# A change to a kernel

A Trainium2 kernel in Tile. Each change is traced through the code before it is run; then its result is given, and at the end why.

## The inputs

From the reference program:

~~~python
D_MODEL = 1024
BATCH = 1
SEQ = 512
DEPTH = 2
N_MIXERS = 2
N_HEADS = 16
HEAD_DIM = D_MODEL // N_HEADS
Q_BLOCK = 128
SSM_GROUP = 16
N_GROUPS = D_MODEL // SSM_GROUP
STATE = 64
D_FF = ((8 * D_MODEL // 3 + 127) // 128) * 128
CONV_W = 3
N_ATTN = (DEPTH + 1) // 2
N_SSM = DEPTH // 2
EPS = 1e-6
DT_MIN = 1e-3
DT_MAX = 1e-1
kernel_name = "hybrid_stickbreak_s5_convffn_adaln"
_drawn_inputs = setup_inputs
def setup_inputs(seed: int = 0) -> dict:
    key = jax.random.key(seed)
    ks = iter(jax.random.split(key, 40))
    nrm = lambda shape, std: jax.random.normal(next(ks), shape, jnp.float32) * std
    D, G, P, H, F = D_MODEL, N_GROUPS, STATE, SSM_GROUP, D_FF
    n_idx = jnp.arange(P, dtype=jnp.float32)
    inp = {}
    inp["x"] = nrm((BATCH, SEQ, D), 1.0)
    inp["c"] = nrm((BATCH, D), 1.0)
    inp["norm_mix"] = 1.0 + nrm((DEPTH, D), 0.02)
    inp["norm_ffn"] = 1.0 + nrm((DEPTH, D), 0.02)
    inp["w_mod"] = nrm((DEPTH, D, 6 * D), 0.5 * D ** -0.5)
    inp["b_mod"] = nrm((DEPTH, 6 * D), 0.02)
    inp["w_qkv"] = nrm((N_ATTN, D, 3 * D), D ** -0.5)
    inp["w_o_attn"] = nrm((N_ATTN, D, D), D ** -0.5)
    inp["w_in_ssm"] = nrm((N_SSM, D, D), D ** -0.5)
    inp["a_re"] = -0.5 + nrm((N_SSM, G, P), 0.01)
    inp["a_im"] = math.pi * n_idx + nrm((N_SSM, G, P), 0.01)
    inp["log_dt"] = jax.random.uniform(next(ks), (N_SSM, G), jnp.float32,
                                       math.log(DT_MIN), math.log(DT_MAX))
    inp["b_re"] = nrm((N_SSM, G, P, H), (2 * H) ** -0.5)
    inp["b_im"] = nrm((N_SSM, G, P, H), (2 * H) ** -0.5)
    inp["c_re"] = nrm((N_SSM, G, H, P), (2 * P) ** -0.5 * 4.0)
    inp["c_im"] = nrm((N_SSM, G, H, P), (2 * P) ** -0.5 * 4.0)
    inp["d_skip"] = nrm((N_SSM, D), 1.0)
    inp["w_glu"] = nrm((N_SSM, D, D), D ** -0.5)
    inp["b_glu"] = nrm((N_SSM, D), 0.02)
    inp["w_o_ssm"] = nrm((N_SSM, D, D), D ** -0.5)
    inp["w_up"] = nrm((DEPTH, D, 2 * F), D ** -0.5)
    inp["conv_w"] = nrm((DEPTH, CONV_W, 2 * F), CONV_W ** -0.5)
    inp["conv_b"] = nrm((DEPTH, 2 * F), 0.02)
    inp["w_down"] = nrm((DEPTH, F, D), F ** -0.5)
    inp["norm_out"] = 1.0 + nrm((D,), 0.02)
    inp["w_fin"] = nrm((D, 2 * D), 0.5 * D ** -0.5)
    inp["b_fin"] = nrm((2 * D,), 0.02)
    return inp
def setup_inputs(seed=0):
    import zlib
    import numpy as np
    out = dict(_drawn_inputs(seed))
    spreads = {}
    factors = {'norm_mix': 8.0,
     'norm_ffn': 7.087,
     'a_re': 64.0,
     'b_im': 2.688,
     'c_im': 2.677,
     'b_glu': 64.0,
     'conv_b': 7.45,
     'norm_out': 8.333,
     'b_re': 2.978,
     'c_re': 2.949,
     'b_fin': 2.902}
    for name, (base, spread) in spreads.items():
        noise = np.random.default_rng([zlib.crc32(name.encode()), seed]).standard_normal(out[name].shape)
        drawn = base * np.exp(spread * noise) if base else spread * noise
        out[name] = __import__('jax').numpy.asarray(drawn.astype(out[name].dtype))
    for name, factor in factors.items():
        out[name] = (out[name] * factor).astype(out[name].dtype)
    return out
~~~

## The kernel

This version passes the check below. Parts that the changes do not touch are left out, as marked.

~~~python
import math
from contextlib import ExitStack, contextmanager
import concourse.bass as bass
import concourse.tile as tile
from concourse import mybir
F32 = mybir.dt.float32
F32R = mybir.dt.float32r
BF16 = mybir.dt.bfloat16
I32 = mybir.dt.int32
AF = mybir.ActivationFunctionType
ALU = mybir.AluOpType
PSUM = bass.MemoryType.PSUM
DRAM = bass.MemoryType.DRAM
P = 128
T = 512
D = 1024
KD = D // P
F = 2816
NF = F // P
NH = 16
HD = 64
NG = 64
NPAIR = NG // 2
CH = 8
NC = T // CH
EPS = 1e-6
NEG = -1.0e30
NW = 5
MIDK = 3
HEADK = 2
UV = 2
NGLU = 4
NU = 4
MIDN = 4
TAIL = 3
_COLS = [("c0", KD), ("norm_mix", 2 * KD), ("norm_ffn", 2 * KD), ("b_mod", 96), ("norm_out", KD),
         ("b_fin", 16), ("b_glu", KD), ("conv_w", 2 * 3 * 2 * NF), ("conv_b", 2 * 2 * NF),
         ("d_skip", KD), ("log_dt", NPAIR), ("a_re", NPAIR), ("a_im", NPAIR)]
_OFF = {}
_n = 0
for _k, _w in _COLS:
    _OFF[_k] = _n
    _n += _w
NSMALL = _n
def trunk(tc, I, out, tap=lambda *a: None):
    with ExitStack() as ctx:
        _trunk(ctx, tc, I, out, tap)
def _trunk(ctx, tc, I, out, tap):
    nc = tc.nc
    V, S, G, PE, SP = nc.vector, nc.scalar, nc.gpsimd, nc.tensor, nc.sync
    def pool(name, bufs=1, **kw):
        return ctx.enter_context(tc.tile_pool(name=name, bufs=bufs, **kw))
    cp = pool("const")
    wp = pool("wp")
# ... lines 55 to 57 left out
    mm = pool("mm", 6, space=PSUM)
    aux = pool("aux", 2, space=PSUM)
    dram = pool("dram", space=DRAM)
    def bank(p=None, name="ps"):
        p = p or mm
        return p.tile([P, 512], F32, tag="b", name=name)
    x = [xp.tile([P, T], F32, tag=f"x{k}", name=f"x{k}") for k in range(KD)]
    small = cp.tile([P, NSMALL], F32, tag="small", name="small")
    consts = cp.tile([P, 272], F32, tag="consts", name="consts")
    gctx = ExitStack()
    gvp = gctx.enter_context(tc.tile_pool(name="gemv", bufs=1, side="right"))
    cact = gvp.tile([P, D], F32, tag="cact", name="cact")
    junk = gvp.tile([P, D], BF16, tag="junk", name="junk")
    crow = wp.tile([P, D], F32, tag="wraw", bufs=3, name="crow")[0:1, :]
# ... lines 72 to 75 left out
    SP.dma_start(small, I["small"])
    ident = consts[:, 0:128]
    maskf = consts[:, 128:256]
    delta = consts[:, 256:272]
    ones = cp.tile([P, P], F32, tag="ones", name="ones")
    V.memset(ones, 1.0)
    epst = cp.tile([P, 1], F32, tag="epst", name="epst")
    V.memset(epst, EPS)
    identb = cp.tile([P, P], BF16, tag="identb", name="identb")
    maskb = cp.tile([P, P], BF16, tag="maskb", name="maskb")
    V.tensor_copy(identb, ident)
    V.tensor_copy(maskb, maskf)
    def sm(name, i=0, n=KD):
        o = _OFF[name] + i
        return small[:, o:o + n]
    def load_w(src, n=D, l_eng=None, name="w"):
        raw = wp.tile([P, D], F32, tag="wraw", bufs=3, name=name + "_r")
        wh = wp.tile([P, D], F32R, tag="wH", bufs=NW, name=name + "_h")
        wl = wp.tile([P, D], F32R, tag="wL", bufs=NW, name=name + "_l")
        SP.dma_start(raw[:, :n], src)
        S.activation(wh[:, :n], raw[:, :n], AF.Copy)
        (l_eng or V).tensor_tensor(wl[:, :n], raw[:, :n], wh[:, :n].bitcast(F32), ALU.subtract)
        return wh, wl
    def mm3(ps, lhs, rhs, start, stop, pinned=False):
        (ah, al), (bh, bl) = lhs, rhs
        ins = PE.matmul(ps, ah, bh, start=start, stop=False)
        if pinned:
            tc.keep_in_program_order(ins)
        PE.matmul(ps, ah, bl, start=False, stop=False)
        PE.matmul(ps, al, bh, start=False, stop=stop)
    def wk(w, k):
        return w[0][:, k * P:(k + 1) * P], w[1][:, k * P:(k + 1) * P]
    raw = cp.tile([P, 112], F32, tag="modraw", name="modraw")
    mod = cp.tile([P, 112], F32, tag="mod", name="mod")
    G.memset(raw, 0.0)
    def gemv_step(col, pinned=True, w=None):
        if w is None:
            w = gvp.tile([P, D], F32, tag="wg", bufs=2, name=f"wg{col}")
        SP.dma_start(w, I["w_modT"][col * P:(col + 1) * P, :])
        ins = V.scalar_tensor_tensor(junk, w, 1.0, cact, ALU.mult, ALU.mult, accum_out=raw[:, col:col + 1])
        if pinned:
            tc.keep_in_program_order(ins)
    def gemv_fin(col, n=KD):
        b = sm("b_mod", col, n) if col < 96 else sm("b_fin", col - 96, n)
        V.tensor_tensor(mod[:, col:col + n], raw[:, col:col + n], b, ALU.add)
    def mcol(l, v, j):
        return l * 48 + v * 8 + j
    bgq = []
    for l, v in [(0, 2), (0, 3), (0, 4), (0, 5)] + [(1, v) for v in range(6)] + [(2, 0), (2, 1)]:
        for j in range(KD):
            bgq.append((mcol(l, v, j), None))
        bgq.append((None, mcol(l, v, 0)))
    def bg(n):
        while n > 0 and bgq:
            c, f = bgq.pop(0)
            if c is None:
                gemv_fin(f)
            else:
                gemv_step(c)
                n -= 1
        if bgq and bgq[0][0] is None:
            gemv_fin(bgq.pop(0)[1])
    def scale_of(name, l, base):
        a = cp.tile([P, KD], F32, tag=f"A{name}{l}", name=f"A{name}{l}")
        V.scalar_tensor_tensor(a, mod[:, base:base + KD], 1.0, sm(name, l * KD), ALU.add, ALU.mult)
        return a
    HALF = (slice(0, T // 2), slice(T // 2, T))
    FULL = slice(0, T)
    def new_acc():
        return np_.tile([P, T], F32, tag="acc", bufs=1, name="acc")
    def acc_sq(acc, k, cr=FULL):
        if k == 0:
            S.activation(acc[:, cr], x[0][:, cr], AF.Square)
        else:
            sq = np_.tile([P, T], F32, tag="sq", bufs=2, name="sq")
            S.activation(sq[:, cr], x[k][:, cr], AF.Square)
            V.tensor_tensor(acc[:, cr], acc[:, cr], sq[:, cr], ALU.add)
    def rstd_new(acc):
        return dict(acc=acc, ps=bank(aux, "stat"), dg=np_.tile([P, T], F32, tag="dg", bufs=1, name="dg"), bc={})
    def pe_pin(ins):
        tc.keep_in_program_order(ins)
    def sqrt_table(acc):
        warm = np_.tile([P, 1], F32, tag="warm", bufs=1, name="warm")
        tc.keep_in_program_order(S.activation(warm, acc[:, 0:1], AF.Sqrt, scale=1.0 / D))
    def rstd_stat(R, cr, pinned=False):
        t0, t1 = cr.start // P, cr.stop // P
        ps, dg = R["ps"], R["dg"]
        for i in range(t0, t1):
            ins = PE.matmul(ps[:, i:i + 1], R["acc"][:, i * P:(i + 1) * P], ones[:, 0:1], start=True, stop=True)
            if pinned:
                pe_pin(ins)
        v, sd, y, t = (np_.tile([P, 4], F32, tag=g, bufs=2, name=g)[:, :t1 - t0] for g in ("nv", "nsd", "ny", "ntm"))
        S.activation(sd, ps[:, t0:t1], AF.Sqrt, bias=epst, scale=1.0 / D)
        V.tensor_scalar(v, ps[:, t0:t1], 1.0 / D, EPS, ALU.mult, ALU.add)
        V.reciprocal(y, sd)
# ... lines 171 to 173 left out
        for i in range(t0, t1):
            V.tensor_scalar(dg[:, i * P:(i + 1) * P], ident, y[:, i - t0:i - t0 + 1], None, ALU.mult)
    def rstd_bc(R, cr, pl, pinned=False):
        bc = bank(pl, "rbc")
        ins = PE.matmul(bc[:, cr], ones, R["dg"][:, cr], start=True, stop=True)
        if pinned:
            pe_pin(ins)
        R["bc"][cr.start] = bc
    def new_h():
        hh = [hp_.tile([P, T], F32R, tag=f"hH{k}", name=f"hH{k}") for k in range(KD)]
        hl = [hp_.tile([P, T], F32R, tag=f"hL{k}", name=f"hL{k}") for k in range(KD)]
        return hh, hl
    pin = {}
    def half_cols(ap, cr):
        return ap.rearrange("p (j c) -> p j c", j=CH)[:, :, cr.start // CH:cr.stop // CH]
    def norm_tile(h, k, bc, a, b, cr=FULL, perm=False):
        n = cr.stop - cr.start
        t = np_.tile([P, T], F32, tag="nt1", bufs=2, name="nt1")[:, :n]
        u = np_.tile([P, T], F32, tag="nt2", bufs=1, name="nt2")[:, :n]
# ... lines 193 to 195 left out
        hf = hh.bitcast(F32)
        src = t
        if perm:
            hh, hl = half_cols(h[0][k], cr), half_cols(h[1][k], cr)
            hf = hh.bitcast(F32)
            u = u.rearrange("p (j c) -> p j c", j=CH)
            src = t.rearrange("p (c j) -> p j c", j=CH)
        act = S.activation(hh, src, AF.Identity, bias=b[:, k:k + 1], scale=a[:, k:k + 1])
        eng = V if k < UV and cr.start == 0 else G
        pin["pool"] = eng.tensor_scalar(u, src, a[:, k:k + 1], b[:, k:k + 1], ALU.mult, ALU.add)
        dve = V.tensor_tensor(hl, u, hf, ALU.subtract)
        if first:
            pin["head"] = [act, pin["pool"], dve]
    @contextmanager
    def behind_head():
        with ExitStack() as st:
            for ins in pin["head"]:
                st.enter_context(tc.issue_after(ins.ins))
            yield
    def resid(mt, ps, gate, cr, acc2, perm):
        xs, pv = x[mt][:, cr], ps[:, cr]
        if perm:
            xs = xs.rearrange("p (c j) -> p j c", j=CH)
            pv = half_cols(ps, cr)
        V.scalar_tensor_tensor(xs, pv, gate, xs, ALU.mult, ALU.add)
        if acc2 is not None:
            acc_sq(acc2, mt, cr)
    def out_proj(wsrc, rhs, gcol, acc2, nm, tail=TAIL, perm=False, n=D, after=lambda: None):
        nk = len(rhs)
        whole = KD - (tail if acc2 is not None else 0)
        def cols(ap, cr):
            return half_cols(ap, cr) if perm and cr != FULL else ap[:, cr]
        def run(ps, w, cr, mid=None):
            for k in range(nk):
                mk = MIDK if nk > 6 else MIDN
                if mid and k == mk:
                    mid()
                mm3(cols(ps, cr), wk(w, k), (cols(rhs[k][0], cr), cols(rhs[k][1], cr)), k == 0, k == nk - 1, bool(mid) and k == mk)
        def gate(mt):
            return mod[:, gcol + mt:gcol + mt + 1]
        for mt in range(whole):
            w = load_w(wsrc(mt), n=n, name=f"{nm}{mt}")
            ps = bank(name=f"{nm}{mt}")
            run(ps, w, FULL)
            resid(mt, ps, gate(mt), FULL, acc2, perm)
            after()
        ws = [(mt, load_w(wsrc(mt), n=n, name=f"{nm}{mt}"), bank(name=f"{nm}{mt}")) for mt in range(whole, KD)]
        if acc2 is None:
            return None
        sqrt_table(acc2)
        R = rstd_new(acc2)
        ca, cb = HALF
        for mt, w, ps in ws:
            run(ps, w, ca)
            resid(mt, ps, gate(mt), ca, acc2, perm)
        rstd_stat(R, ca)
        for mt, w, ps in ws:
            run(ps, w, cb, mid=(lambda: rstd_bc(R, ca, aux, True)) if mt == KD - 1 else None)
            resid(mt, ps, gate(mt), cb, acc2, perm)
        return R
    def ffn(l, R, prep=None):
        b = mod[:, mcol(l, 3, 0):mcol(l, 3, 0) + KD]
        a = scale_of("norm_ffn", l, mcol(l, 4, 0))
        h = new_h()
        acc2 = new_acc()
        with ExitStack() as fc:
            fp = fc.enter_context(tc.tile_pool(name=f"ffn{l}", bufs=1, reuse_waits="tile"))
            def up_w(i, s):
                r = (l * 2 * NF + 2 * i + s) * P
                return load_w(I["w_up"][r:r + P, :], name=f"up{l}_{i}_{s}", l_eng=G if i < 2 else V), bank(name=f"up{l}_{i}_{s}")
            def conv(i, s, ps):
                mt = s * NF + i
                ca = fp.tile([P, T], F32, tag=f"ca{s}", bufs=2, name=f"ca{s}")
                cw = _OFF["conv_w"] + l * 3 * 2 * NF + mt
                cb = _OFF["conv_b"] + l * 2 * NF + mt
                tapw = [small[:, cw + q * 2 * NF:cw + q * 2 * NF + 1] for q in range(3)]
                S.activation(ca, ps, AF.Identity, bias=small[:, cb:cb + 1], scale=tapw[2])
                V.scalar_tensor_tensor(ca[:, 1:], ps[:, :T - 1], tapw[1], ca[:, 1:], ALU.mult, ALU.add)
                V.scalar_tensor_tensor(ca[:, 2:], ps[:, :T - 2], tapw[0], ca[:, 2:], ALU.mult, ALU.add)
                return ca
            def glu(i, j, cg, cv):
                S.activation(cg, cg, AF.Silu)
                m = fp.tile([P, T], F32, tag="gm", bufs=1, name="gm")
                V.tensor_tensor(m, cg, cv, ALU.mult)
                gh = fp.tile([P, T], F32R, tag=f"gH{j}", name=f"gH{i}")
                gl = fp.tile([P, T], F32R, tag=f"gL{j}", name=f"gL{i}")
                S.activation(gh, m, AF.Copy)
                V.tensor_tensor(gl, m, gh.bitcast(F32), ALU.subtract)
                return gh, gl
            i0 = 0
            step = None
            for gi, gn in enumerate((8, 8, 6)):
                gs = []
                i = i0
                if gi == 0:
                    hd = [(q, s) + up_w(q, s) for q in range(2) for s in range(2)]
                    for cr in HALF:
                        for k in range(KD):
                            if cr.start == 0 and k == 2:
                                rstd_stat(R, HALF[1], True)
                            if cr.start == 0 and k == 6:
                                rstd_bc(R, HALF[1], mm, True)
                            norm_tile(h, k, R["bc"][cr.start], a, b, cr)
                            for _, _, w, ps in hd:
                                mm3(ps[:, cr], wk(w, k), (h[0][k][:, cr], h[1][k][:, cr]), k == 0, k == KD - 1)
                    for q in range(2):
                        gs.append(glu(q, q, *(conv(q, s, hd[2 * q + s][3]) for s in range(2))))
                    i = 2
                    step = prep(fc) if prep else (lambda: None)
                for i in range(i, i0 + gn):
                    av = []
                    for s in range(2):
                        with behind_head() if i < 4 else ExitStack():
                            w, ps = up_w(i, s)
                        for k in range(KD):
                            mm3(ps, wk(w, k), (h[0][k], h[1][k]), k == 0, k == KD - 1)
                        av.append(conv(i, s, ps))
                    gs.append(glu(i, i - i0, *av))
                    bg(3)
                    step()
                def after():
                    bg(1)
                    step()
                R2 = out_proj(lambda mt: I["w_down"][(l * KD + mt) * P:(l * KD + mt + 1) * P, i0 * P:(i0 + gn) * P], gs, mcol(l, 5, 0),
                         acc2 if gi == 2 else None, f"dn{l}_{gi}_", tail=TAIL, n=gn * P, after=after)
                i0 += gn
            while step():
                pass
        return R2
    def attention(acc):
        with ExitStack() as ac:
            ap = ac.enter_context(tc.tile_pool(name="attn", bufs=1, reuse_waits="tile"))
            R = rstd_new(acc)
            rstd_stat(R, FULL)
            rstd_bc(R, FULL, aux)
            psb = R["bc"][0]
            rb = np_.tile([P, T], F32, tag="sq", bufs=2, name="rb")
            S.activation(rb, psb, AF.Copy)
            h = new_h()
            a = cp.tile([P, KD], F32, tag="Amix0", name="Amix0")
            vb = [bank(mm if i < 6 else aux, f"v{i}") for i in range(8)]
            wgs = ap.tile([P, 4, D], F32, tag="vn", name="wgs")
            for k in range(KD):
                gemv_step(mcol(0, 1, k), False, wgs[:, (2 * k) % 4, :])
                gemv_step(mcol(0, 0, k), k == 0, wgs[:, (2 * k + 1) % 4, :])
                gemv_fin(mcol(0, 1, k), 1)
                gemv_fin(mcol(0, 0, k), 1)
                V.scalar_tensor_tensor(a[:, k:k + 1], mod[:, mcol(0, 1, k):mcol(0, 1, k) + 1], 1.0, sm("norm_mix", k, 1), ALU.add, ALU.mult)
                norm_tile(h, k, rb if k > 1 else psb, a, mod[:, 0:KD])
                w = load_w(I["w_v"][k * P:(k + 1) * P, :], name=f"wv{k}", l_eng=G)
                for i in range(8):
                    nb, tt = divmod(i, 4)
                    mm3(vb[i], (h[0][k][:, tt * P:(tt + 1) * P], h[1][k][:, tt * P:(tt + 1) * P]),
                        (w[0][:, nb * 512:(nb + 1) * 512], w[1][:, nb * 512:(nb + 1) * 512]), k == 0, k == KD - 1)
            vn = ap.tile([P, 4, D], F32, tag="vn", name="vn")
            for i in range(8):
                nb, tt = divmod(i, 4)
                dst = vn[:, tt, nb * 512:(nb + 1) * 512]
                if i % 2:
                    V.tensor_copy(dst, vb[i])
                else:
                    S.activation(dst, vb[i], AF.Copy)
            tap("vn", vn)
            scale = HD ** -0.5
            oT = [None] * 8
            def proj(pr):
                r = []
                for s, nm in enumerate("qk"):
                    w = load_w(I["w_qk"][(2 * pr + s) * P:(2 * pr + s + 1) * P, :], name=f"w{nm}{pr}", l_eng=G if s else V)
                    ps = bank(name=f"{nm}{pr}")
                    for k in range(KD):
                        mm3(ps, wk(w, k), (h[0][k], h[1][k]), k == 0, k == KD - 1)
                    if s:
                        th, tl = (ap.tile([P, T], F32R, tag=g, bufs=2, name=f"{g}{pr}") for g in ("kH", "kL"))
                    else:
                        th, tl = (np_.tile([P, T], F32, tag=g, bufs=2, name=f"q_{g}{pr}").bitcast(F32R) for g in ("sq", "nt1"))
                    S.activation(th, ps, AF.Copy)
                    V.tensor_tensor(tl, ps, th.bitcast(F32), ALU.subtract)
                    r.append((th, tl))
                return r
            def att(pr, qT, kT):
                w = [[None] * 4 for _ in range(2)]
                for i in range(4):
                    n = (i + 1) * P
                    zs = []
                    for h2 in range(2):
                        r = slice(h2 * HD, (h2 + 1) * HD)
                        z = bank(aux, f"z{pr}_{i}_{h2}")
                        m = max(n, 2 * P)
                        for qp, kp in ((0, 0), (0, 1), (1, 0)):
                            PE.matmul(z[:, :m], qT[qp][r, i * P:(i + 1) * P], kT[kp][r, :m], start=qp + kp == 0, stop=False)
                        zs.append(z)
                    for h2 in range(2):
                        PE.matmul(zs[h2][:, i * P:n], identb, maskb, start=False, stop=True)
                    for h2 in range(2):
                        be = ap.tile([P, T], F32, tag="be", bufs=8, name="be")
                        om = ap.tile([P, T + 1], F32, tag="om", bufs=4, name="om")
                        S.activation(be[:, :n], zs[h2][:, :n], AF.Sigmoid, scale=scale)
                        S.activation(om[:, :n], zs[h2][:, :n], AF.Sigmoid, scale=-scale)
                        G.memset(om[:, n:n + 1], 1.0)
                        V.tensor_tensor_scan(om[:, :n][:, ::-1], om[:, :n][:, ::-1], om[:, :n][:, ::-1], 1.0, ALU.mult, ALU.bypass)
                        G.tensor_tensor(be[:, :n], be[:, :n], om[:, 1:n + 1], ALU.mult)
                        w[h2][i] = be
                wT = [[None] * 3 for _ in range(2)]
                for gi, js in enumerate(((0,), (1,), (2, 3))):
                    for h2 in range(2):
                        pt = bank(name=f"t{pr}_{h2}_{gi}")
                        c = 0
                        for j in js:
                            for i in range(j, 4):
                                PE.transpose(pt[:, c:c + P], w[h2][i][:, j * P:(j + 1) * P], ident)
                                c += P
                        t = ap.tile([P, T], F32, tag="wT", bufs=4, name="wT")
                        if h2:
                            V.tensor_copy(t[:, :c], pt[:, :c])
                        else:
                            S.activation(t[:, :c], pt[:, :c], AF.Copy)
                        wT[h2][gi] = t
                po = bank(name=f"o{pr}")
                for j in range(4):
                    for h2 in range(2):
                        src = wT[h2][min(j, 2)]
                        src = src[:, 256:384] if j == 3 else src[:, :T - j * P]
                        hd = (2 * pr + h2) * HD
                        PE.matmul(po[h2 * HD:(h2 + 1) * HD, j * P:], vn[:, j, hd:hd + HD], src, start=j == 0, stop=j == 3)
                o = ap.tile([P, T], F32, tag=f"o{pr}", name=f"oT{pr}")
                S.activation(o, po, AF.Copy)
                tap(f"o{pr}", o)
                oT[pr] = o
            qk = proj(0)
            for pr in range(8):
                nxt = proj(pr + 1) if pr < 7 else None
                att(pr, *qk)
                qk = nxt
                bg(3)
            oh, ol = new_h()
            for k in range(KD):
                S.activation(oh[k], oT[k], AF.Copy)
                V.tensor_tensor(ol[k], oT[k], oh[k].bitcast(F32), ALU.subtract)
            acc2 = new_acc()
            R = out_proj(lambda mt: I["w_oa"][mt * P:(mt + 1) * P, :], list(zip(oh, ol)), mcol(0, 2, 0), acc2, "wo")
        return R
    sB = dram.tile([8, P, 2, 512], F32, tag="sB", name="sB")
    sC = dram.tile([8, P, 2, 4 * 144], F32, tag="sC", name="sC")
    sT = dram.tile([8, P, 8, P], F32, tag="sT", name="sT")
    sR = dram.tile([8, P, 4, 256], F32, tag="sR", name="sR")
    def ssm_prep(fc):
        pp = fc.enter_context(tc.tile_pool(name="prep", bufs=1, reuse_waits="tile"))
        E = G
        def v32(tag, n=NPAIR, dt=F32, bufs=1):
            return pp.tile([P, n], dt, tag=tag, bufs=bufs, name=tag)
        def expo(dst, src, tg):
            xx, k, r, p = (v32(f"e{q}") for q in range(4))
            ki = v32("eki", dt=I32)
            MAGIC = 12582912.0
            V.tensor_scalar(xx, src, -87.0, 88.0, ALU.max, ALU.min)
            V.tensor_scalar(k, xx, 1.4426950408889634, MAGIC, ALU.mult, ALU.add)
            V.tensor_scalar(k, k, MAGIC, None, ALU.subtract)
# ... lines 454 to 462 left out
        def gen():
# ... lines 464 to 473 left out
            MAGIC = 12582912.0
# ... lines 475 to 478 left out
            V.scalar_tensor_tensor(r, k, -3.019916050561233e-07, r, ALU.mult, ALU.add)
            V.tensor_scalar(r, r, 3.1415925, -3.1415925, ALU.min, ALU.max)
            S.activation(si, r, AF.Sin)
            V.scalar_tensor_tensor(r, r, -1.0, r, ALU.mult, ALU.max)
            V.tensor_scalar(r, r, -1.0, math.pi / 2, ALU.mult, ALU.add)
            S.activation(co, r, AF.Sin)
            tmp, tmp2 = v32("c1"), v32("c2")
            def cmul(orr, oi, ar, ai, br, bi, t1, t2, e=E):
                e.tensor_tensor(t1, ar, br, ALU.mult)
                e.tensor_tensor(t2, ai, bi, ALU.mult)
                e.tensor_tensor(orr, t1, t2, ALU.subtract)
                e.tensor_tensor(t1, ar, bi, ALU.mult)
                e.tensor_tensor(t2, ai, br, ALU.mult)
                e.tensor_tensor(oi, t1, t2, ALU.add)
            pw = pp.tile([P, 2, 9, NPAIR], F32, tag="pw", name="pw")
# ... lines 494 to 500 left out
            er = pp.tile([P, 6, 2, NPAIR], F32, tag="er", name="er")
            def sq(d, sr, si_):
                cmul(d[:, 0, :], d[:, 1, :], sr, si_, sr, si_, tmp, tmp2)
# ... lines 504 to 528 left out
            pt_ = tc1.enter_context(tc.tile_pool(name="prept", bufs=1, reuse_waits="tile"))
            HP = NPAIR // 2
            for hb in range(2):
                ps_ = slice(hb * HP, (hb + 1) * HP)
                tb = pt_.tile([P, 2, HP, NC], F32, tag="tb", name="tb")
                tt = pt_.tile([P, 2, HP, 32], F32, tag="tt", name="tt")
                E.memset(tb[:, 0, :, 0:1], 1.0)
                E.memset(tb[:, 1, :, 0:1], 0.0)
                for q in range(6):
# ... lines 538 to 540 left out
                    if q > 3:
                        yield
                def put(slot, ap):
                    SP.dma_start(sR[hb * 4:(hb + 1) * 4, :, slot, :].rearrange("b p n -> p b n"), ap.rearrange("p (b q) c -> p b (q c)", b=4))
                put(0, tb[:, 0])
                put(1, tb[:, 1])
                ns = pt_.tile([P, HP, NC], F32, tag="rho", name="ns")
                E.tensor_scalar(ns, tb[:, 1], -1.0, 0.0, ALU.mult, ALU.add)
                put(2, ns)
                rho = pt_.tile([P, HP, NC], F32, tag="rho", name="rho")
# ... lines 551 to 556 left out
            pb = tc2.enter_context(tc.tile_pool(name="prepb", bufs=1, reuse_waits="tile"))
            kza = pb.tile([P, 2, 112 + P], F32, tag="kz", name="kz")
            E.memset(kza[:, :, :112], 0.0)
            pwb = pp.tile([P, 2, NPAIR, 8], F32, tag="pwb", name="pwb")
# ... lines 561 to 563 left out
            for bi in range(8):
                qs = slice(bi * 4, bi * 4 + 4)
                bc = pb.tile([P, 4, 4, 16], F32, tag="bc", bufs=1, name="bc")
                for q, nm in enumerate(("b_re", "b_im", "c_re", "c_im")):
                    SP.dma_start(bc[:, q, :, :].rearrange("p a b -> p (a b)"), I[nm][:, bi * 64:(bi + 1) * 64])
                def br(ap, n):
                    return ap.rearrange("p (q o) -> p q o", o=1).to_broadcast([P, 4, n])
                bb = pb.tile([P, 2, 4, 16], F32, tag="bb", bufs=2, name="bb")
                t1 = pb.tile([P, 4 * 144], F32, tag="t1", name="t1")
                t2 = pb.tile([P, 4 * 144], F32, tag="t2", name="t2")
                def v3(t, n):
                    return t[:, :4 * n].rearrange("p (q o) -> p q o", q=4)
                cmul(bb[:, 0], bb[:, 1], bc[:, 0], bc[:, 1], br(fr[:, qs], 16), br(fi[:, qs], 16), v3(t1, 16), v3(t2, 16))
                bl = pb.tile([P, 2, 4, 8, 16], F32, tag="bl", name="bl")
                cl = pb.tile([P, 2, 4, 9, 16], F32, tag="cl", name="cl")
                def v4(t, a):
                    return t[:, :4 * a * 16].rearrange("p (q a h) -> p q a h", q=4, a=a)
                def pv(ri):
                    return pwb[:, ri, qs, :].rearrange("p q (a o) -> p q a o", o=1).to_broadcast([P, 4, 8, 16])
                def bv(ri):
                    return bb[:, ri].rearrange("p q (o h) -> p q o h", o=1).to_broadcast([P, 4, 8, 16])
                cmul(bl[:, 0], bl[:, 1], bv(0), bv(1), pv(0), pv(1), v4(t1, 8), v4(t2, 8))
                yield
                def cpv(ri):
                    v = pw[:, ri, :, qs].rearrange("p a q -> p q a")
                    return v.rearrange("p q (a o) -> p q a o", o=1).to_broadcast([P, 4, 9, 16])
                def cv(ri):
                    return bc[:, 2 + ri].rearrange("p q (o h) -> p q o h", o=1).to_broadcast([P, 4, 9, 16])
# ... lines 592 to 600 left out
                bt = pb.tile([P, 2, 512], F32, tag="bt", name="bt")
                for ri in range(2):
                    pt = bank(aux, f"pt{bi}_{ri}")
                    for q in range(4):
                        PE.transpose(pt[:, q * P:(q + 1) * P], bl[:, ri, q].rearrange("p a h -> p (a h)"), ident)
                    S.activation(bt[:, ri, :], pt, AF.Copy)
                SP.dma_start(sB[bi].rearrange("p r n -> p (r n)"), bt.rearrange("p r n -> p (r n)"))
                yield
                bd = pb.tile([P, 2, 4, 32], F32, tag="bd", name="bd")
                E.memset(bd, 0.0)
                for g2 in range(2):
                    rr = slice(g2 * 64, g2 * 64 + 64)
                    E.tensor_copy(bd[rr, :, :, g2 * 16:g2 * 16 + 16], bb[rr])
                pk = bank(aux, f"pk{bi}")
                for ri in range(2):
                    for q in range(4):
                        PE.matmul(pk[q * 32:(q + 1) * 32, :P], bd[:, ri, q, :], cl[:, ri, q, 0:8, :].rearrange("p a h -> p (a h)"), start=ri == 0, stop=ri == 1)
                kz = kza[:, bi % 2, :]
                S.activation(kz[:, 112:], pk[:, :P], AF.Copy)
                V.scalar_tensor_tensor(kz[:, 112:128], delta, sm("d_skip", bi, 1), kz[:, 112:128], ALU.mult, ALU.add)
                for j in range(8):
# ... lines 622 to 626 left out
        def step():
            try:
                with tc.issue_after(pin["pool"].ins):
                    next(g)
                return True
            except StopIteration:
                return False
        return step
    sU = dram.tile([8, CH, P, NC], F32, tag="sU", name="sU")
    def ssm(R):
        b = mod[:, mcol(1, 0, 0):mcol(1, 0, 0) + KD]
        a = scale_of("norm_mix", 1, mcol(1, 1, 0))
        h = new_h()
        with ExitStack() as zc:
            zp = zc.enter_context(tc.tile_pool(name="ssz", bufs=1, reuse_waits="tile"))
            zf = [zp.tile([P, T], F32, tag=f"z{k}", name=f"z{k}") for k in range(KD)]
            with ExitStack() as sc:
                sp = sc.enter_context(tc.tile_pool(name="ssm", bufs=1, reuse_waits="tile"))
# ... lines 645 to 647 left out
                def tick(cost):
                    owed[0] += cost
                    if dense and owed[0] >= owed[1]:
                        owed[0] -= owed[1]
                        dense.pop(0)()
                def st_load(bi):
                    d = blk[bi]
                    d["B"] = sp.tile([P, 2, 512], F32, tag="pB", bufs=2, name="pB")
                    d["R"] = sp.tile([P, 4, 256], F32, tag="pR", bufs=2, name="pR")
                    d["T"] = sp.tile([P, 8, P], F32, tag="pT", bufs=2, name="pT")
                    d["C"] = sp.tile([P, 2, 4, 144], F32, tag="pC", bufs=2, name="pC")
                    SP.dma_start(d["B"].rearrange("p r n -> p (r n)"), sB[bi].rearrange("p r n -> p (r n)"))
                    SP.dma_start(d["R"].rearrange("p r n -> p (r n)"), sR[bi].rearrange("p r n -> p (r n)"))
                    SP.dma_start(d["T"].rearrange("p r n -> p (r n)"), sT[bi].rearrange("p r n -> p (r n)"))
                    SP.dma_start(d["C"].rearrange("p r q n -> p (r q n)"), sC[bi].rearrange("p r n -> p (r n)"))
                def u_out(bi, ps):
                    d = blk[bi]
                    ut = sp.tile([P, T], F32, tag="ut", bufs=2, name="ut")
                    S.activation(ut, ps, AF.Copy)
                    SP.dma_start(sU[bi].rearrange("j p c -> p j c"), ut.rearrange("p (j c) -> p j c", j=CH))
                    u = d["u"] = sp.tile([P, 8, NC], F32, tag="u", bufs=NU, name="u")
                    SP.dma_start(u.rearrange("p g c -> p (g c)"), sU[bi].rearrange("j (h g) c -> (j h) (g c)", g=8))
                def st_scan(bi):
                    d = blk[bi]
                    u = d["u"]
                    pv = bank(aux, name=f"pv{bi}")
                    for q in range(4):
                        for ri in range(2):
                            for g2 in range(2):
                                PE.matmul(pv[g2 * 64:g2 * 64 + 64, ri * 256 + q * 64:ri * 256 + q * 64 + 64],
                                          d["B"][:, ri, q * P + g2 * 64:q * P + g2 * 64 + 64], u[:, 2 * q + g2, :], start=True, stop=True)
                                tick(0.07)
                    R = d["R"]
                    v2 = pv.rearrange("p (r n) -> p r n", r=2)
                    cosb = R[:, 0:1, :].to_broadcast([P, 2, 256])
                    def tmp(tag):
                        return sp.tile([P, 2, 256], F32, tag=tag, name=tag)
# ... lines 685 to 693 left out
                    st = d["st"] = sp.tile([P, 2, 4, NC], F32, tag="st", bufs=2, name="st")
# ... lines 695 to 698 left out
                def st_out(bi):
# ... lines 700 to 713 left out
                    yn = d["yn"] = sp.tile([P, 8, 4, 16], F32, tag="yn", bufs=2, name="yn")
                    S.activation(yn.rearrange("p i q h -> p q i h"), py.rearrange("p (q i h) -> p q i h", q=4, i=8), AF.Copy)
                def st_tr(bi):
                    yn = blk[bi]["yn"]
                    pz = bank(aux, f"pz{bi}")
                    for i in range(8):
                        for g2 in range(2):
                            rr = slice(g2 * 64, g2 * 64 + 64)
                            PE.matmul(pz[rr, i * NC:(i + 1) * NC], yn[rr, i].rearrange("p q h -> p (q h)"), ident[rr, g2 * 64:g2 * 64 + 64], start=True, stop=True)
                            tick(0.07)
                    S.activation(zf[bi], pz, AF.Gelu_apprx_tanh)
                    tap(f"z{bi}", zf[bi])
                def u_w(bi):
                    return load_w(I["w_in"][bi * P:(bi + 1) * P, :], name=f"win{bi}", l_eng=G)
                def stage(s_, n_dense):
                    cost = 1.12 * (s_ < 8) + 2.9 * (0 <= s_ - 1 < 8) + 1.12 * (0 <= s_ - 2 < 8)
                    owed[0], owed[1] = 0.0, cost / max(1, n_dense)
                    if s_ < 8:
                        st_scan(s_)
                    if 0 <= s_ - 1 < 8:
                        st_out(s_ - 1)
                    if s_ + 1 < 8:
                        st_load(s_ + 1)
                    if 0 <= s_ - 2 < 8:
                        st_tr(s_ - 2)
                    flush()
                def flush():
                    while dense:
                        dense.pop(0)()
# ... lines 743 to 755 left out
                def u_units(bi):
                    with behind_head():
                        w = u_w(bi)
                    ps = bank(name=f"u{bi}")
                    def unit(k):
                        mm3(ps, wk(w, k), (h[0][k], h[1][k]), k == 0, k == KD - 1)
                        if k == KD - 1:
                            u_out(bi, ps)
                    dense.extend(lambda k=k: unit(k) for k in range(KD))
# ... lines 765 to 771 left out
                def glu_units(k):
                    w = load_w(I["w_gluk"][k * P:(k + 1) * P, :], n=NGLU * P, name=f"wglk{k}", l_eng=G)
                    S.activation(zh[0][k], zf[k], AF.Copy)
                    V.tensor_tensor(zh[1][k], zf[k], zh[0][k].bitcast(F32), ALU.subtract)
                    dense.extend(lambda mt=mt: mm3(gb[mt], wk(w, mt), (zh[0][k], zh[1][k]), k == 0, k == KD - 1) for mt in range(NGLU))
# ... lines 777 to 779 left out
            gp = zc.enter_context(tc.tile_pool(name="ssg", bufs=1, reuse_waits="tile"))
            gz = []
            for mt in range(KD):
# ... lines 783 to 789 left out
                sg = gp.tile([P, T], F32, tag="sg", bufs=2, name="sgl")
                S.activation(sg, ps, AF.Sigmoid, bias=sm("b_glu", mt, 1))
                V.tensor_tensor(sg, sg, zf[mt], ALU.mult)
                gh = gp.tile([P, T], F32R, tag=f"gzH{mt}", name=f"gzH{mt}")
                gl = gp.tile([P, T], F32R, tag=f"gzL{mt}", name=f"gzL{mt}")
# ... lines 795 to 798 left out
            R = out_proj(lambda mt: I["w_os"][mt * P:(mt + 1) * P, :], gz, mcol(1, 2, 0), acc2, "wos", perm=True)
# ... lines 800 to 807 left out
    R = attention(acc)
    for k in range(KD):
        tap(f"x1_{k}", x[k])
    R = ffn(0, R, prep=ssm_prep)
# ... lines 812 to 815 left out
    R = ssm(R)
    for k in range(KD):
        tap(f"x3_{k}", x[k])
    R = ffn(1, R)
    a = scale_of("norm_out", 0, mcol(2, 1, 0))
    b = mod[:, mcol(2, 0, 0):mcol(2, 0, 0) + KD]
    with tc.tile_pool(name="fin", bufs=1, reuse_waits="tile") as op:
        rstd_stat(R, HALF[1])
        rstd_bc(R, HALF[1], mm)
        for cr in HALF:
            for k in range(KD):
                t = op.tile([P, T // 2], F32, tag="t", bufs=4, name="ft")
                o = op.tile([P, T // 2], F32, tag="o", bufs=16, name="fo")
# ... lines 829 to 836 left out
    def pack(w):
        k, m = w.shape
        return w.reshape(k // P, P, m // P, P).transpose(2, 1, 0, 3).reshape(m, k)
    def vec(v):
        return v.reshape(-1, P).T
    def pairs(v):
        return v.reshape(NPAIR, 2 * 64).T
    def pairs16(v):
        return v.reshape(NPAIR, P, 16).transpose(1, 0, 2).reshape(P, NPAIR * 16)
    i = {k: np.asarray(v) for k, v in i.items()}
    g = np.arange(D).reshape(8, 4, 2, 16)
    perm = g.transpose(0, 2, 1, 3).reshape(D)
# ... lines 849 to 892 left out
def kernel(**inputs):
# ... lines 894 to 898 left out
    aps = {k: nc.dram_tensor(f"in_{k}_dram", arrays[f"in_{k}_dram"].shape, F32, kind="ExternalInput").ap()
           for k in (n[3:-5] for n in arrays)}
    out = nc.dram_tensor("out_0_dram", (D, T), F32, kind="ExternalOutput").ap()
# ... lines 902 to 907 left out
~~~

## The check

Each version is built for the chip and then run in the instruction-level simulator with its race detector on. The run must end, and the outputs must be finite and agree with the reference within bounds. A version can fail by a data race, a semaphore race, a deadlock, NaN or inf, wrong values, a read of memory that it has not written, or a refusal by the build. The simulator fills memory that was never written with NaN and refuses most reads of bytes that still belong to an earlier tile. Tile gives a tile its slot at its first write; tiles of one tag take their slots in the order in which the code first writes them, while other ready work may be reordered; a deadlock over slots is found when the kernel is built.

## Change 1, to the kernel above

~~~diff
--- before.py
+++ after.py
@@ -31,6 +31,8 @@
 UV = 2
 NGLU = 4
 NU = 4
+NPRE = 4
+NWT = 4
 MIDN = 4
 TAIL = 3
 _COLS = [("c0", KD), ("norm_mix", 2 * KD), ("norm_ffn", 2 * KD), ("b_mod", 96), ("norm_out", KD),
@@ -220,13 +222,13 @@
         V.scalar_tensor_tensor(xs, pv, gate, xs, ALU.mult, ALU.add)
         if acc2 is not None:
             acc_sq(acc2, mt, cr)
-    def out_proj(wsrc, rhs, gcol, acc2, nm, tail=TAIL, perm=False, n=D, after=lambda: None):
+    def out_proj(wsrc, rhs, gcol, acc2, nm, tail=TAIL, perm=False, n=D, after=lambda: None, part=()):
         nk = len(rhs)
         whole = KD - (tail if acc2 is not None else 0)
         def cols(ap, cr):
             return half_cols(ap, cr) if perm and cr != FULL else ap[:, cr]
-        def run(ps, w, cr, mid=None):
-            for k in range(nk):
+        def run(ps, w, cr, mid=None, k0=0):
+            for k in range(k0, nk):
                 mk = MIDK if nk > 6 else MIDN
                 if mid and k == mk:
                     mid()
@@ -234,9 +236,11 @@
         def gate(mt):
             return mod[:, gcol + mt:gcol + mt + 1]
         for mt in range(whole):
-            w = load_w(wsrc(mt), n=n, name=f"{nm}{mt}")
-            ps = bank(name=f"{nm}{mt}")
-            run(ps, w, FULL)
+            if mt < len(part):
+                w, ps, k0 = part[mt]
+            else:
+                w, ps, k0 = load_w(wsrc(mt), n=n, name=f"{nm}{mt}"), bank(name=f"{nm}{mt}"), 0
+            run(ps, w, FULL, k0=k0)
             resid(mt, ps, gate(mt), FULL, acc2, perm)
             after()
         ws = [(mt, load_w(wsrc(mt), n=n, name=f"{nm}{mt}"), bank(name=f"{nm}{mt}")) for mt in range(whole, KD)]
@@ -358,13 +362,15 @@
             tap("vn", vn)
             scale = HD ** -0.5
             oT = [None] * 8
+            qk = [None] * 8
+            wts = [None] * 8
             def proj(pr):
-                r = []
-                for s, nm in enumerate("qk"):
-                    w = load_w(I["w_qk"][(2 * pr + s) * P:(2 * pr + s + 1) * P, :], name=f"w{nm}{pr}", l_eng=G if s else V)
-                    ps = bank(name=f"{nm}{pr}")
-                    for k in range(KD):
-                        mm3(ps, wk(w, k), (h[0][k], h[1][k]), k == 0, k == KD - 1)
+                units, r = [], []
+                qk[pr] = r
+                def unit(s, w, ps, k):
+                    mm3(ps, wk(w, k), (h[0][k], h[1][k]), k == 0, k == KD - 1)
+                    if k < KD - 1:
+                        return
                     if s:
                         th, tl = (ap.tile([P, T], F32R, tag=g, bufs=2, name=f"{g}{pr}") for g in ("kH", "kL"))
                     else:
@@ -372,68 +378,114 @@
                     S.activation(th, ps, AF.Copy)
                     V.tensor_tensor(tl, ps, th.bitcast(F32), ALU.subtract)
                     r.append((th, tl))
-                return r
-            def att(pr, qT, kT):
-                w = [[None] * 4 for _ in range(2)]
-                for i in range(4):
-                    n = (i + 1) * P
-                    zs = []
+                for s, nm in enumerate("qk"):
+                    w = load_w(I["w_qk"][(2 * pr + s) * P:(2 * pr + s + 1) * P, :], name=f"w{nm}{pr}", l_eng=G if s else V)
+                    ps = bank(name=f"{nm}{pr}")
+                    units += [lambda s=s, w=w, ps=ps, k=k: unit(s, w, ps, k) for k in range(KD)]
+                return units
+            def z_row(pr, i):
+                qT, kT = qk[pr]
+                if i == 0:
+                    wts[pr] = [[None] * 4 for _ in range(2)]
+                n = (i + 1) * P
+                m = max(n, 2 * P)
+                zs = []
+                for h2 in range(2):
+                    r = slice(h2 * HD, (h2 + 1) * HD)
+                    z = bank(aux, f"z{pr}_{i}_{h2}")
+                    for qp, kp in ((0, 0), (0, 1), (1, 0)):
+                        PE.matmul(z[:, :m], qT[qp][r, i * P:(i + 1) * P], kT[kp][r, :m], start=qp + kp == 0, stop=False)
+                    zs.append(z)
+                for h2 in range(2):
+                    PE.matmul(zs[h2][:, i * P:n], identb, maskb, start=False, stop=True)
+                for h2 in range(2):
+                    be = ap.tile([P, T], F32, tag="be", bufs=8, name="be")
+                    om = ap.tile([P, T + 1], F32, tag="om", bufs=4, name="om")
+                    S.activation(be[:, :n], zs[h2][:, :n], AF.Sigmoid, scale=scale)
+                    S.activation(om[:, :n], zs[h2][:, :n], AF.Sigmoid, scale=-scale)
+                    G.memset(om[:, n:n + 1], 1.0)
+                    V.tensor_tensor_scan(om[:, :n][:, ::-1], om[:, :n][:, ::-1], om[:, :n][:, ::-1], 1.0, ALU.mult, ALU.bypass)
+                    G.tensor_tensor(be[:, :n], be[:, :n], om[:, 1:n + 1], ALU.mult)
+                    wts[pr][h2][i] = be
+            wT = {}
+            def t_grp(pr, gi):
+                js = ((0,), (1,), (2, 3))[gi]
+                for h2 in range(2):
+                    pt = bank(name=f"t{pr}_{h2}_{gi}")
+                    c = 0
+                    for j in js:
+                        for i in range(j, 4):
+                            PE.transpose(pt[:, c:c + P], wts[pr][h2][i][:, j * P:(j + 1) * P], ident)
+                            c += P
+                    t = ap.tile([P, T], F32, tag="wT", bufs=NWT, name="wT")
+                    if h2:
+                        V.tensor_copy(t[:, :c], pt[:, :c])
+                    else:
+                        S.activation(t[:, :c], pt[:, :c], AF.Copy)
+                    wT[pr, h2, gi] = t
+            po = {}
+            def av(pr, js):
+                if 0 in js:
+                    po[pr] = bank(name=f"o{pr}")
+                for j in js:
                     for h2 in range(2):
-                        r = slice(h2 * HD, (h2 + 1) * HD)
-                        z = bank(aux, f"z{pr}_{i}_{h2}")
-                        m = max(n, 2 * P)
-                        for qp, kp in ((0, 0), (0, 1), (1, 0)):
-                            PE.matmul(z[:, :m], qT[qp][r, i * P:(i + 1) * P], kT[kp][r, :m], start=qp + kp == 0, stop=False)
-                        zs.append(z)
-                    for h2 in range(2):
-                        PE.matmul(zs[h2][:, i * P:n], identb, maskb, start=False, stop=True)
-                    for h2 in range(2):
-                        be = ap.tile([P, T], F32, tag="be", bufs=8, name="be")
-                        om = ap.tile([P, T + 1], F32, tag="om", bufs=4, name="om")
-                        S.activation(be[:, :n], zs[h2][:, :n], AF.Sigmoid, scale=scale)
-                        S.activation(om[:, :n], zs[h2][:, :n], AF.Sigmoid, scale=-scale)
-                        G.memset(om[:, n:n + 1], 1.0)
-                        V.tensor_tensor_scan(om[:, :n][:, ::-1], om[:, :n][:, ::-1], om[:, :n][:, ::-1], 1.0, ALU.mult, ALU.bypass)
-                        G.tensor_tensor(be[:, :n], be[:, :n], om[:, 1:n + 1], ALU.mult)
-                        w[h2][i] = be
-                wT = [[None] * 3 for _ in range(2)]
-                for gi, js in enumerate(((0,), (1,), (2, 3))):
-                    for h2 in range(2):
-                        pt = bank(name=f"t{pr}_{h2}_{gi}")
-                        c = 0
-                        for j in js:
-                            for i in range(j, 4):
-                                PE.transpose(pt[:, c:c + P], w[h2][i][:, j * P:(j + 1) * P], ident)
-                                c += P
-                        t = ap.tile([P, T], F32, tag="wT", bufs=4, name="wT")
-                        if h2:
-                            V.tensor_copy(t[:, :c], pt[:, :c])
-                        else:
-                            S.activation(t[:, :c], pt[:, :c], AF.Copy)
-                        wT[h2][gi] = t
-                po = bank(name=f"o{pr}")
-                for j in range(4):
-                    for h2 in range(2):
-                        src = wT[h2][min(j, 2)]
+                        src = wT[pr, h2, min(j, 2)]
                         src = src[:, 256:384] if j == 3 else src[:, :T - j * P]
                         hd = (2 * pr + h2) * HD
-                        PE.matmul(po[h2 * HD:(h2 + 1) * HD, j * P:], vn[:, j, hd:hd + HD], src, start=j == 0, stop=j == 3)
-                o = ap.tile([P, T], F32, tag=f"o{pr}", name=f"oT{pr}")
-                S.activation(o, po, AF.Copy)
-                tap(f"o{pr}", o)
-                oT[pr] = o
-            qk = proj(0)
-            for pr in range(8):
-                nxt = proj(pr + 1) if pr < 7 else None
-                att(pr, *qk)
-                qk = nxt
+                        PE.matmul(po[pr][h2 * HD:(h2 + 1) * HD, j * P:], vn[:, j, hd:hd + HD], src, start=j == 0, stop=j == 3)
+                if 3 in js:
+                    o = ap.tile([P, T], F32, tag=f"o{pr}", name=f"oT{pr}")
+                    S.activation(o, po[pr], AF.Copy)
+                    tap(f"o{pr}", o)
+                    oT[pr] = o
+            def window(pr, units):
+                g = math.ceil(len(units) / 4)
+                def fill():
+                    for _ in range(min(g, len(units))):
+                        units.pop(0)()
+                pv = pr - 1
+                fill()
+                if pv >= 0:
+                    t_grp(pv, 0)
+                    t_grp(pv, 1)
+                if pr < 8:
+                    z_row(pr, 0)
+                fill()
+                if pv >= 0:
+                    t_grp(pv, 2)
+                    av(pv, (0, 1))
+                if pr < 8:
+                    z_row(pr, 1)
+                fill()
+                if pv >= 0:
+                    av(pv, (2, 3))
+                if pr < 8:
+                    z_row(pr, 2)
+                fill()
+                if pr < 8:
+                    z_row(pr, 3)
+            for u in proj(0):
+                u()
+            for pr in range(7):
+                window(pr, proj(pr + 1))
                 bg(3)
             oh, ol = new_h()
-            for k in range(KD):
+            def split(k):
                 S.activation(oh[k], oT[k], AF.Copy)
                 V.tensor_tensor(ol[k], oT[k], oh[k].bitcast(F32), ALU.subtract)
+            def wsrc(mt):
+                return I["w_oa"][mt * P:(mt + 1) * P, :]
+            part = [(load_w(wsrc(mt), name=f"wo{mt}"), bank(name=f"wo{mt}")) for mt in range(NPRE)]
+            def wo_units(ks):
+                return [lambda mt=mt, k=k: mm3(part[mt][1], wk(part[mt][0], k), (oh[k], ol[k]), k == 0, False) for mt in range(NPRE) for k in ks]
+            for k in range(6):
+                split(k)
+            window(7, wo_units(range(6)))
+            split(6)
+            window(8, wo_units((6,)))
+            split(7)
             acc2 = new_acc()
-            R = out_proj(lambda mt: I["w_oa"][mt * P:(mt + 1) * P, :], list(zip(oh, ol)), mcol(0, 2, 0), acc2, "wo")
+            R = out_proj(wsrc, list(zip(oh, ol)), mcol(0, 2, 0), acc2, "wo", part=[(w, ps, 7) for w, ps in part])
         return R
     sB = dram.tile([8, P, 2, 512], F32, tag="sB", name="sB")
     sC = dram.tile([8, P, 2, 4 * 144], F32, tag="sC", name="sC")
~~~

### Trace

1. The diff, hunk by hunk.
 - Constants `NPRE = 4`, `NWT = 4`.
 - `out_proj` gains `part`; `run` gains `k0`. For `mt < len(part)`, a weight and a PSUM bank are handed in.
 - `proj` returns 16 closures. Its q and k banks keep tag "b" of `mm`, and its results go to `qk[pr]`.
 - `att` is cut into `z_row` (aux banks, tags "be" and "om"), `t_grp` (mm banks, tag "wT" with `bufs=NWT`) and `av` (mm bank `po[pr]`, tile `o{pr}`).
 - `window` interleaves them. The driver runs windows 0..8, and `bg(3)` runs in the first seven only.
 - Four `wo` weights and banks are opened before window 7, and `split` is called per k.

2. Closures and names. `proj(1)` gives 16 units, so `g = 4`. Fill 1 runs q with k=0..3, fill 2 finishes q and copies it, fills 3 and 4 do the same for kT. `r` therefore receives q, then k, and `z_row` unpacks `qT, kT = qk[pr]` in the next window. Defaults bind s, w, ps and k. Window 0 follows a complete `proj(0)`. These hold.

3. Tag "be", 8 slots. Do rows of pair pr need slots that pair pr-1 still holds? `t_grp(pv, 0)` and `t_grp(pv, 1)` come before `z_row(pr, 0)`. Row 0 is read only by group 0, row 1 by groups 0 and 1, so four slots are free for row 0. `t_grp(pv, 2)` precedes `z_row(pr, 1)` and frees the rest. Closed by that order.

4. `new_h()` for `oh, ol`. The old h tiles are last read by the units of `proj(7)`, all popped in window 6. The first `split` follows. `oT[0..5]` exist: window 6 runs `av(5, (2, 3))`. `oT[6]` comes from window 7 before `split(6)`, and `oT[7]` from window 8 before `split(7)`. Closed.

5. Weights. `NW = 5`; four `wo` pairs are held and `wo4` takes the fifth. Then `wo5` needs `wo0` released, which `run(..., k0=7)` does earlier in the code. Accumulation: k==0 starts, k=1..6 do neither, and k=7 stops through `k == nk - 1`. Each group owns its bank, so no other start clears its written-bits, which the Trainium skill's PSUM page says cover the whole bank. Closed.

6. Tag "wT", 4 slots. A pair makes six: g0 (2), g1 (2), g2 (2). In `window`, `t_grp(pv, 2)` stands before `av(pv, (0, 1))`. Can the g2 copies get slots? The four slots hold g0 and g1, whose only readers are `av` for j=0 and j=1. So the g2 copies must wait for `av` j=0, later in the code. The scheduler may place ready work ahead, so this resolves provided `av` j=0 can run at that moment. It needs vn, the g0 tiles and a bank for `po[pr]`.

7. Does `po` find a bank? First writes of tag "b" go in code order, so `po` comes after both g2 transposes, which fill `t{pr}_0_2` and `t{pr}_1_2`. These banks are released only by their copies, which wait as in step 6. Thus at least two banks for g2 plus one for `po` are needed at once, beside everything else held.
 - Window 1, pair 0: q(1) is complete and evacuated by fill 2. Held: two g2 banks, then `po`. Three of 6: fine.
 - Window 7, pair 6: 24 units, `g = 6`, mt-major, so fill 1 writes `wo0` and fill 2 writes `wo1`. Held: wo0, wo1, two g2 banks, `po`: five of 6. `av` j=0 runs, the g2 copies proceed, then wo2 and wo3 open. Fine.

8. Window 8, pair 7. `wo_units((6,))` gives 4 units, `g = 1`. On entry wo0..wo3 are all open: `part` banks get `stop` only in `out_proj` at k=7. That leaves 2 of 6.
 - `t_grp(7, 0)`: two banks, copied to two wT slots, freed. Pair 6's g2 slots are released by `av(6, (2, 3))`, so slots are there.
 - `t_grp(7, 1)`: likewise; wT now holds g0 and g1, four of `NWT = 4`.
 - `t_grp(7, 2)`: transposes take the last two banks, and the copies find no wT slot.
 - `av(7, (0, 1))`: `bank(name="o7")` needs a seventh bank.

9. Could something break the ring? wT g0 is freed only by `av` j=0; that writes `po[7]`; a bank comes only from a g2 copy or from a finished wo accumulation. The g2 copy needs a wT slot. The wo groups end with `(oh[7], ol[7])`, from `split(7)`, from `oT[7]`, which is copied from `po[7]`. Suppose only the first g2 transpose has run: a bank is then free, but `t7_1_2` is written before `o7` in code order and takes it. Every way out returns to `po[7]`. The cycle holds on every schedule, and a deadlock over slots is found when the kernel is built. `aux` is a separate pool and lends no bank.

10. The lost `bg(3)`. Formerly 8 × 3 = 24 steps finished groups (0,2), (0,3) and (0,4), with the trailing `gemv_fin(32)`. Now 21 steps leave (0,4) at five columns. `scale_of("norm_ffn", 0, mcol(0, 4, 0))` in `ffn(0)` reads `mod[:, 32:40]`, and no printed line has written them by then; `G.memset(raw, 0.0)` covers `raw`, not `mod`. That would be a read of unwritten bytes, NaN in the simulator, unless a left-out line before `attention` calls `bg`. It could only be met after a build that succeeds.

11. Left-out lines in `norm_tile`, `rstd_stat` and the others do not open banks in windows 7 and 8 of attention.

12. Weighing. Two faults stand: the slot cycle of step 9, met at build time on every schedule, and the unwritten gate columns of step 10, met only when running. The first comes earlier, so the expected result is a deadlock over four wo banks, two g2 transpose banks and the missing bank for `o7`, with `NWT = 4` closing the ring.

Verdict before the run: it deadlocks (chance of passing: 3 in 100).

### Result

The version deadlocked.

~~~text
DeadlockException: Deadlock detected!
Tile up0_0_0_r_2779 (needed by I-2782, InstDMACopy from kernel.py::97) is waiting for a slot of tag 'wraw' of pool 'wp' (bufs=3); all of that tag's slots are held by wo5_r_2547, wo6_r_2554, wo7_r_2561.
Tile wo5_h_2548 (needed by I-2551, InstActivation from kernel.py::98) is waiting for a slot of tag 'wH' of pool 'wp' (bufs=5); all of that tag's slots are held by wo0_h_2164, wo1_h_2171, wo2_h_2178, wo3_h_2185, wo4_h_2513.
Tile wg39_3227 (needed by I-3228, InstDMACopy from kernel.py::116) is waiting for a slot of tag 'wg' of pool 'gemv' (bufs=2); all of that tag's slots are held by wg37_3221, wg38_3224.
Tile wT_2458 (needed by I-2459, InstActivation from kernel.py::424) is waiting for a slot of tag 'wT' (without tag= or offset=, a tile's tag is its name) of pool 'attn' (bufs=4); all of that tag's slots are held by wT_2430, wT_2437, wT_2443, wT_2449.
Tile o7_2466 (needed by I-2467, InstMatmult from kernel.py::435) is waiting for a slot of tag 'b' of pool 'mm' (bufs=6); all of that tag's slots are held by t7_0_2_2454, t7_1_2_2460, wo0_2169, wo1_2176, wo2_2183, wo3_2190.
If the tiles on a line above must be live at the same time, raise bufs= for their tag or give some of them another tag.
  line 954, in kernel: with tile.TileContext(nc, schedule_with_timeline_sim=True) as tc:
~~~

## Trying a fix

Steps 8 and 9: t7_0_2, t7_1_2 and wo0 to wo3 fill the six banks, o7 is the seventh, and wT_2458 waits behind four held slots. The wo5_h_2548 and wraw lines follow from that. Step 10's unwritten columns are mended too; wg39_3227 is still queued.

~~~diff
--- before.py
+++ after.py
@@ -453,6 +453,6 @@
                 fill()
                 if pv >= 0:
+                    av(pv, (0, 1))
                     t_grp(pv, 2)
-                    av(pv, (0, 1))
                 if pr < 8:
                     z_row(pr, 1)
@@ -482,4 +482,5 @@
                 split(k)
             window(7, wo_units(range(6)))
+            bg(3)
             split(6)
             window(8, wo_units((6,)))
~~~

With av j=0 and j=1 first, o7 takes the fifth bank and frees all four wT slots; both g2 transposes can then pass through the sixth bank in turn. z_row(pr, 1) still follows t_grp(pr-1, 2), so the eight be slots suffice. No space is added. The eighth bg(3) writes columns 37 to 39 and triggers gemv_fin(32) before ffn. The remaining risk is a hidden fault in later slots or left-out lines. Chance of passing: 91 in 100.

The patched version passed the check.

The run confirms that the patched version, not run on a chip, builds and passes. The swap cures the slot fault and keeps the change's interleaving. What it gives up is the place of the group 2 transposes ahead of `av` j = 0 and j = 1 in the code. Both hunks ran together: the pass does not prove that `bg(3)` alone was needed, though the count of 24 steps speaks for it.

## Why change 1 failed

The rule: a tile whose writers are the last readers of another tag's tiles, and so free that tag's slots, must be able to get its own slot before producers that wait for those slots take the rest. It comes from first writes of one tag following code order. The old `att` had the same order and four wT slots, but no wo banks were open beside it: two transpose banks and `po` fitted in six. For the columns of `mod`, the rule is that a write must stand before its read in the code; the eighth `bg(3)` saw to that before the change.

On a chip. The build stops while the instructions are being ordered, so no program exists and nothing reaches a chip.

The trace in hindsight. Steps 8 and 9 decided it, and the message confirms them. Two slips changed nothing. Step 12 calls the columns of step 10 gate columns, but `mod[:, 32:40]` goes to `scale_of("norm_ffn", ...)`; the gate columns of `ffn(0)` start at `mcol(0, 5, 0)`, which is 40. And step 7 says "Window 1, pair 0: q(1) is complete", but window 1 receives `proj(2)`, so it is q(2); the count of three banks stands.

Step 10's second fault, 21 steps instead of 24, was never met on its own by a run: the build stopped first, and the patched version restores `bg(3)` after `window(7, ...)` together with the swap. It stands on the printed count, and the message agrees: wg37_3221, wg38_3224 and wg39_3227 are numbered after up0_0_0_r_2779, a tile of `ffn(0)` that is made after `scale_of`, so no left-out line had run these columns earlier.

To carry over. When a change keeps accumulation banks open across pipelined stages, recount the shared tag at every stage, the last included, in first-write order. Check that a tile whose writers free another tag's slots can get its own slot before producers waiting for those slots take the remainder. When a loop loses an iteration, recount the background work that it carried.
